# A change to a kernel

A Trainium2 kernel in raw Bass. Each change is traced through the code before it is run; then its result is given, and at the end why.

## The inputs

From the reference program:

~~~python
D_MODEL = 1024
BATCH = 1
SEQ = 256
DEPTH = 1
HEAD_DIM = 64
BRANCH_WIDTH = D_MODEL // 2
N_BRANCH = 3
CONV_WIDTH = BRANCH_WIDTH
CONV_K = 3
FOX_HEADS = BRANCH_WIDTH // HEAD_DIM
SWA_HEADS = BRANCH_WIDTH // HEAD_DIM
SWA_KV_HEADS = 2
SWA_GROUP = SWA_HEADS // SWA_KV_HEADS
WINDOW = 128
BLOCK = 128
N_BUCKETS = 32
MAX_DISTANCE = WINDOW
MEM_LEN = 256
X_HEADS = 4
X_HEAD_DIM = D_MODEL // X_HEADS
_FF_RAW = -(-8 * D_MODEL // 3)
D_FF = -(-_FF_RAW // 256) * 256
IN_COLS = (3 * CONV_WIDTH + 3 * FOX_HEADS * HEAD_DIM + FOX_HEADS
           + (SWA_HEADS + 2 * SWA_KV_HEADS) * HEAD_DIM + N_BRANCH * D_MODEL)
RMS_EPS = 1e-6
NEG_INF = -1e30
HG_HEADS = 8
HG_KEY_DIM = 128
HG_VAL_DIM = D_MODEL // HG_HEADS
HG_KEY = HG_HEADS * HG_KEY_DIM
HG_VAL = HG_HEADS * HG_VAL_DIM
HG_CHUNK = 64
SG_GROUPS = 8
SG_GROUP_DIM = 64
SG_WIDTH = SG_GROUPS * SG_GROUP_DIM
SG_CHUNK = 128
FFN_HIDDEN = ((8 * D_MODEL // 3 + 255) // 256) * 256
PLE_DIM = 256
EPS = 1e-6
def setup_inputs(seed=0):
    out = dict(first_inputs(seed))
    for name, value in second_inputs(seed + 1).items():
        if name != "x":
            out[name + "_2"] = value
    return out
def setup_inputs(seed=0):
    import zlib
    import numpy as np
    out = dict(_drawn_inputs(seed))
    spreads = {}
    factors = {'sink': 7.578,
     'xattn_norm_g': 4.187,
     'mem_norm_g': 2.726,
     'hg_norm_2': 2.713,
     'sg_ln_g_2': 2.677,
     'sg_ln_b_2': 5.68}
    for name, (base, spread) in spreads.items():
        noise = np.random.default_rng([zlib.crc32(name.encode()), seed]).standard_normal(out[name].shape)
        drawn = base * np.exp(spread * noise) if base else spread * noise
        out[name] = jnp.asarray(drawn.astype(out[name].dtype))
    for name, factor in factors.items():
        out[name] = (out[name] * factor).astype(out[name].dtype)
    return out
~~~

## The kernel

This version passes the check below. Parts that the changes do not touch are left out, as marked.

~~~python
import numpy as np
import concourse.bass as bass
from concourse import mybir
F32 = mybir.dt.float32
F32R = mybir.dt.float32r
U8 = mybir.dt.uint8
ALU = mybir.AluOpType
ACT = mybir.ActivationFunctionType
X_AXIS = mybir.AxisListType.X
P = 128
T = 256
EPS = 1e-6
# ... lines 13 to 27 left out
def constants():
# ... lines 29 to 43 left out
    small = np.zeros((32, 768), np.float32)
    small[:, 0:384] = (np.arange(32)[:, None] == bucket[None, :]) & inside[None, :]
    small[0:8, 384:768] = np.where(inside, 0.0, NEG)[None, :]
    return {"c_big": big, "c_masks": masks, "c_small": small}
class Signal:
    def __init__(self, nc, name):
        self.sem, self.n, self.at = nc.alloc_semaphore(name), 0, {}
        self.counted = False
    def up(self, what):
        self.n += 1
        assert self.at.get(what, self.n) == self.n, what
        self.at[what] = self.n
        return self.sem, 1
    def on(self, what):
        return self.sem, self.at[what] if self.counted else 1
# ... lines 59 to 61 left out
    def then_inc(self, *_):
        return self
# ... lines 64 to 68 left out
def build(nc, d, out):
    def at(name, shape, dt, kb):
        return nc.alloc_sbuf_tensor_at(name, shape, dt, offset=BASE + int(kb * KB))
# ... lines 72 to 74 left out
    def sem(name):
        return nc.alloc_semaphore(name)
# ... lines 77 to 91 left out
    X = at("xres", [P, 8, T], F32, 96)
# ... lines 93 to 115 left out
    YH = at("y_hi", [P, 12, T], F32R, 104)
    YL = at("y_lo", [P, 12, T], F32R, 116)
    bias = at("bias", [P, 8, 256], F32, 128)
    Lb = [at(f"lb{i}", [P, 384], F32, 136 + 1.5 * i) for i in range(3)]
    PT = [at(f"pt{i}", [P, 384], F32, kb) for i, kb in enumerate((140.5, 142, 203, 204.5))]
    small = at("small", [32, 768], F32, 120)
    bt = at("bt", [8, 384], F32, 124)
# ... lines 123 to 129 stand in the diff
    xL = [at(f"xl{i}", [P, 2, T], F32, 192 + 2 * i) for i in range(2)]
    xPT = [at(f"xpt{i}", [P, 2, T], F32, 196 + 2 * i) for i in range(2)]
    OX = (at("ox_hi", [P, 8, T], F32R, 104), at("ox_lo", [P, 8, T], F32R, 112))
    PR = pair("pr", 22, 104)
    silu = [at(f"silu{i}", [P, 2, T], F32, 148 + 2 * i) for i in range(4)]
    prod = [at(f"prod{i}", [P, 2, T], F32, 156 + 2 * i) for i in range(4)]
# ... lines 136 to 184 left out
    st = sc[:, 176:188]
    mv = sc[:, 188:192]
    var = sc[:, 96:98]
    banks = [nc.alloc_psum_tensor(f"ps{i}", [P, 1024], F32) for i in range(4)]
    Sb = [banks[2][:, 0:512], banks[2][:, 512:1024]]
# ... lines 190 to 195 stand in the diff
    def by_rows(s):
        return banks[s][:, :].rearrange("p (t n) -> p t n", t=2)
    ENDS = [(0, 0, 512), (1, 0, 256), (1, 256, 512)]
    def end_at(end):
        return (banks[0][:, 0:512], banks[0][:, 512:768], banks[2][:, 0:256])[end]
# ... lines 201 to 205 left out
        return mg[:, :, 512 * g:512 * g + 512]
    def rows4(R, nm=4):
        return R[:, :].unsqueeze(1).broadcast_to([P, nm, T])
    def g_col(name, k):
        return GC[:, G_AT[name] + k:G_AT[name] + k + 1]
# ... lines 211 to 217 stand in the diff
    def signal(name):
        signals.append(Signal(nc, name))
        return signals[-1]
    unit_done, half_done = signal("pe_unit"), signal("pe_half")
    pe_turn, pe_sum, pe_score, pe_val = (signal(f"pe_{n}") for n in ("turn", "sum", "score", "value"))
    hi_done, a_split, a_evac, a_stat, a_soft, a_mix = (signal(f"act_{n}") for n in (
        "hi", "split", "evac", "stat", "soft", "mix"))
    p_pad = signal("pool_pad")
    lo_done, v_split, v_evac, v_stat, v_soft, v_mix = (signal(f"dve_{n}") for n in (
# ... lines 227 to 345 left out
    def sync(e):
# ... lines 347 to 358 left out
        x_v = d["x"].rearrange("a (t p) n -> p (a t) n", p=P)
        m_v = d["mem"].rearrange("a (t p) n -> p (a t) n", p=P)
        e.dma_start(ident[:, :], d["c_big"][:, 0:128]).then_inc(s_id, 16)
        e.dma_start(x_tm[:, :, 0:256], x_v[:, :, 0:256]).then_inc(s_x[0], 16)
        fetch(0)
        e.dma_start(x_tm[:, :, 256:512], x_v[:, :, 256:512]).then_inc(s_x[1], 16)
        fetch(1)
        e.dma_start(x_tm[:, :, 512:1024], x_v[:, :, 512:1024]).then_inc(s_x[2], 16)
        e.dma_start(small[:, :], d["c_small"]).then_inc(s_small, 16)
# ... lines 368 to 390 left out
        e.wait_ge(s_scr, 16)
        for g in range(8):
            e.dma_start(bias[16 * g:16 * g + 16, :, :],
                        bass.AP(scratch, 127 - 16 * g, [[383, 16], [16 * 384, 8], [1, 256]])).then_inc(s_bias, 16)
        fetch_for("svf", "sq", "cc")
        e.dma_start(mk[:, :, :], d["c_masks"].rearrange("p (l n) -> p l n", l=5)).then_inc(s_mk, 16)
# ... lines 397 to 405 stand in the diff
            fetch_for_pair(e, fetch, "mo", k)
        fetch_for("mk0", "mk1", "xq0", "xq1", "mv0", "mv1")
        for k in range(2):
            fetch_for_pair(e, fetch, "xo", k)
        def gating_loads():
            e.wait_ge(*v_split.on(("ox", 3)))
# ... lines 412 to 431 left out
        e.wait_ge(*v_split.on(("ao", 1, 1)))
# ... lines 433 to 446 left out
    def tensor(e):
# ... lines 448 to 454 left out
        def unit(name, i, H, s, ready=None, free=None, K=8, nm=4, width=P, off=0):
# ... lines 456 to 463 left out
            if k0 + nk == K:
                tiles.sort()
            last_wait = None
            for at_, (m, kk) in enumerate(tiles):
# ... lines 468 to 471 left out
                for j, (a, b) in enumerate(((wh, hi_x), (wh, lo_x), (wl, hi_x))):
                    mm = e.matmul(ps[0:width, m * T:(m + 1) * T], a[:, kk, m * width:(m + 1) * width], b[:, off + k, :],
                                  start=k == 0 and j == 0 and m % 2 == 0, stop=k == K - 1 and j == 2,
# ... lines 475 to 477 left out
                elif k == K - 1 and m == 1:
                    mm.then_inc(*half_done.up((name, 0)))
        def piece(name, H, s, ready=None, free=None, K=8, last=False, middle=None, direct=(), early=None):
            last_wait = None
            for n, k0, nk in U[name]:
# ... lines 483 to 487 left out
                if last and k0 + nk == K:
                    tiles.sort()
                for m, kk in tiles:
# ... lines 491 to 496 left out
                    if early is not None and m == 1 and k == K - 4:
                        early()
                    c, at_ = slice(m * P, (m + 1) * P), 512 * m
                    if m in direct:
                        for j, (a, b) in enumerate(((wh, H[0]), (wh, H[1]), (wl, H[0]))):
                            mm = e.matmul(banks[s][:, at_:at_ + T], a[:, kk, c], b[:, k, :], start=k == 0 and j == 0,
                                          stop=k == K - 1 and j == 2, skip_group_check=True)
                    else:
                        e.matmul(banks[s][:, at_:at_ + 512], wh[:, kk, c], H[2][:, :, k, :], start=k == 0, stop=False,
                                 skip_group_check=True)
                        mm = e.matmul(banks[s][:, at_ + T:at_ + 512], wl[:, kk, c], H[0][:, k, :], start=False,
                                      stop=k == K - 1, skip_group_check=True)
                    if last and m == 0 and k == K - 1:
# ... lines 510 to 533 left out
        def both(names, H, ss, ready=None, frees=(None, None), between=None, K=8, **kw):
# ... lines 535 to 539 left out
        def unit_tm(name, i, H, s, free=None, ncol=512, K=8, off=0):
            n, k0, nk = U[name][i]
            wh, wl = weights(n)
            if free is not None:
                e.wait_ge(*free)
            arrived(n)
            for t in range(2):
                for kk in range(nk):
                    k = k0 + kk
                    for j, (a, b) in enumerate(((wh, H[0]), (wh, H[1]), (wl, H[0]))):
                        mm = e.matmul(banks[s][:, t * 512:t * 512 + ncol], b[:, off + k, t * P:(t + 1) * P],
                                      a[:, kk, 0:ncol], start=k == 0 and j == 0, stop=k == K - 1 and j == 2,
                                      skip_group_check=True)
            mm.then_inc(*unit_done.up(("unit", n)))
        def turn(name, src, s, g, free, ks=range(4)):
            if free is not None:
                e.wait_ge(*free)
            for k in ks:
                for t_ in range(2):
                    mm = e.transpose(banks[s][:, k * T + t_ * P:k * T + t_ * P + P],
                                     src[:, t_, (4 * g + k) * P:(4 * g + k + 1) * P], ident[:, :])
                if k % 2:
                    mm.then_inc(*pe_turn.up((name, g, k // 2)))
        def rows_of(name, s, free):
# ... lines 564 to 568 left out
            mm.then_inc(*pe_sum.up(f"rows {name}"))
# ... lines 570 to 630 left out
        e.transpose(banks[3][:, 512:528], g_tm[0:16, :], ident[0:16, 0:16]).then_inc(*pe_turn.up("gains a"))
        e.wait_ge(s_x[0], 16)
        turn("x", x_tm, 1, 0, None, (0, 1))
        keep_busy(4)
        def x_ready(k):
            return v_split.on(("x", k // 2))
# ... lines 637 to 639 left out
        for j, (a, b) in enumerate(((wh, HA[0]), (wh, HA[1]), (wl, HA[0]))):
            if j == 1:
                e.wait_ge(*v_split.on(("x", 0)))
            elif j == 2:
                e.wait_ge(*lo_done.on(n))
            for k in range(2):
                if j == 0 and k == 1:
                    e.wait_ge(s_x[1], 16)
                    turn("x", x_tm, 1, 0, None, (2, 3))
# ... lines 649 to 656 left out
        turn("x", x_tm, 2, 1, None)
        unit("fq", 1, HA, 0, x_ready)
        e.wait_ge(s_small, 16)
        e.wait_ge(s_rb, 16)
        e.matmul(banks[3][0:8, 0:384], relb, small[:, 0:384], start=True, stop=True).then_inc(*pe_sum.up("rel"))
        unit("fq", 2, HA, 0, x_ready)
        rows_of("x", 3, v_stat.on("bt"))
        unit("fq", 3, HA, 0, x_ready)
# ... lines 665 to 675 stand in the diff
        turn("mem", m_tm, 3, 1, v_split.on(("mem", 1)))
        for i, (n, k0, nk) in enumerate(U["svf"]):
            wh, wl = weights(n)
            if i == 0:
                e.wait_ge(*v_evac.on("fk"))
# ... lines 681 to 688 left out
        def scores(i):
# ... lines 690 to 695 left out
            if i == 0:
                e.wait_ge(*p_pad.on("heads"))
                e.wait_ge(*v_evac.on("fk"))
                e.wait_ge(*a_evac.on(("fv", 1)))
# ... lines 700 to 710 left out
            e.matmul(S[:, P:P + T], qq[:, P:T], kk_[:, 0:T], start=False, stop=True,
                     skip_group_check=True).then_inc(*pe_score.up(("attn", i)))
        def probs(i):
            L = Lb[i % 3]
            e.wait_ge(*v_soft.on(("p", i)))
            if i == 0:
                e.wait_ge(*v_stat.on(("rows", "mem")))
            if i >= 1:
                e.wait_ge(*a_soft.on(("pt", i - 1)))
            for j in range(3):
                mm = e.transpose(Tb[:, j * P:(j + 1) * P], L[:, j * P:(j + 1) * P], ident[:, :])
            mm.then_inc(*pe_turn.up(("attn", i)))
        def values(j):
            e.wait_ge(*a_soft.on(("pt", 4 * j + 3)))
            if j == 2:
                e.wait_ge(*a_evac.on("sv"))
            if j >= 1:
                e.wait_ge(*v_split.on(("y", j - 1)))
# ... lines 729 to 737 left out
            mm.then_inc(*pe_val.up(("attn", j)))
# ... lines 739 to 746 left out
        rows_of("mem", 3, v_split.on(("mem", 3)))
        e.wait_ge(*a_evac.on("sv"))
# ... lines 749 to 751 left out
        mm.then_inc(*pe_turn.up("sk"))
        unit("sq", 1, HA, 0)
        attention(1)
        linear("cc", HA, 1, None, a_evac.on("sv"), lambda i: attention(2 + i))
        linear("cu", HA, 0, None, v_evac.on("sq"), lambda i: attention(4 + i))
        gate_free = (v_evac.on("cc"), a_stat.on(("gate", 0)), v_evac.on("cb"), *(a_stat.on(("gate", g)) for g in (1, 2, 3)))
        for g in range(6):
            for i in range(2):
                unit_tm(f"gate{g}", i, HA, GATE_BANK[g], gate_free[g] if i == 0 else None)
                attention((6 if g == 0 else 8 + 2 * g) + i)
            if g == 0:
                linear("cb", HA, 0, None, v_evac.on("cu"), lambda i: attention(8 + i))
        Y = (YH, YL)
        e.wait_ge(*v_split.on("conv"))
        unit_tm("br00", 0, Y, 2, v_soft.on(("max", 15)), K=4)
        e.wait_ge(*v_split.on(("y", 1)))
# ... lines 768 to 781 stand in the diff
                turn("mg", mg, 3, 1, v_evac.on("br11"))
        both(("mo0", "mo1"), MG, (0, 1), lambda k: v_split.on(("mg", k // 4)),
             (v_evac.on("br10"), v_split.on(("mg", 0))), turn_merged)
        def h_ready(name):
            return lambda k: v_split.on((name, k // 2))
        def x_scores(h):
# ... lines 788 to 790 left out
            if h >= 2:
                e.wait_ge(*a_soft.on(("xexp", h - 2)))
# ... lines 793 to 797 left out
        def x_probs(h):
            e.wait_ge(*v_soft.on(("xp", h)))
            if h >= 1:
                e.wait_ge(*a_soft.on(("xpt", h - 1)))
# ... lines 802 to 805 left out
            mm.then_inc(*pe_turn.up(("cross", h)))
        def x_values(h):
            O = x_out(h)
            e.wait_ge(*a_soft.on(("xpt", h)))
            e.wait_ge(*a_evac.on((f"mv{h // 2}", 1)))
            if h == 2:
                e.wait_ge(*v_split.on(("ox", 0)))
# ... lines 813 to 816 left out
            mm.then_inc(*pe_val.up(("cross", h)))
        def ox_ready(k):
            return v_split.on(("ox", k // 2))
        linear("mk0", MN, 2, None, v_evac.on("br12"))
        linear("mk1", MN, 3, None, v_split.on(("mg", 1)))
# ... lines 822 to 829 left out
        unit_tm("mv0", 0, MN, 1, v_evac.on("xq0"))
# ... lines 831 to 834 left out
        unit_tm("mv0", 1, MN, 1)
        unit_tm("mv1", 0, MN, 0, v_evac.on("xq1"))
# ... lines 837 to 839 left out
        unit_tm("mv1", 1, MN, 0)
        x_probs(3)
        unit("xo0", 0, OX, 1, ox_ready, a_evac.on(("mv0", 1)))
        x_values(2)
        x_values(3)
        unit("xo1", 0, OX, 0, ox_ready, a_evac.on(("mv1", 1)))
        unit("xo0", 1, OX, 1, ox_ready)
        unit("xo1", 1, OX, 0, ox_ready)
        def ffn(b, ss, ready, free_of, sums_bank, sums_free, name):
            def norm_sums():
                column_sums(name, nsq, sums_bank, sums_free, v_stat.on(("fold", name)))
            for i in range(PIECES):
# ... lines 852 to 858 left out
                if b == "a" and i == 3:
# ... lines 860 to 863 left out
                    mm.then_inc(*pe_turn.up("ws"))
                if b == "a" and i == 0:
                    norm_sums()
        def free_a(i):
            if i == 0:
                return v_split.on(("ox", 3)), v_split.on(("ox", 3))
# ... lines 870 to 873 left out
        for i in range(4):
            free = (v_evac.on("ag9"), v_evac.on("au9"), v_stat.on(("ad", 0)), v_stat.on(("ad", 1)))[i]
            piece(f"ad{i}", PR, i % 2, (lambda k: v_split.on(("prod a", k // 2))) if i == 0 else None, free, K=22)
# ... lines 877 to 907 left out
        def mix_values(i):
# ... lines 909 to 912 left out
            e.wait_ge(*a_evac.on((f"zi{i}", 1)))
            e.wait_ge(*(a_evac.on(("zv", 1)) if i == 0 else v_evac.on("bo")))
            for j in range(2):
# ... lines 916 to 923 left out
                mm.then_inc(*pe_val.up(("mix", i, j)))
# ... lines 925 to 993 left out
        mm.then_inc(*pe_turn.up("p"))
# ... lines 995 to 1044 left out
        for i in range(2):
            e.wait_ge(*(a_stat.on(("ln", "post ffn")) if i == 0 else a_evac.on(("pp", 1))))
            for t_ in range(2):
                for k in range(4):
                    mm = e.transpose(banks[(1, 3)[i]][:, 512 * t_ + k * P:512 * t_ + (k + 1) * P],
                                     X[:, 4 * i + k, t_ * P:(t_ + 1) * P], ident[:, :])
            mm.then_inc(*pe_turn.up(("out", i)))
# ... lines 1052 to 1062 left out
    def scalar(e):
        def hi(n):
# ... lines 1065 to 1068 left out
            if n not in ring:
                e.wait_ge(*(v_stat.on(("merged2", 1, 1)) if n == U["ple0"][0][0] else v_split.on(("prod b", PIECES - 1))))
            elif ring.index(n) >= SPLIT:
                e.wait_ge(*unit_done.on(("unit", ring[ring.index(n) - SPLIT])))
            e.activation(h, r, ACT.Copy).then_inc(*hi_done.up(n))
        def hi_quarter(n, j):
# ... lines 1075 to 1079 left out
            mm = e.activation(h[:, c], r[:, c], ACT.Copy)
# ... lines 1081 to 1088 left out
        def scaled_hi(name, H_, g, src2, gain):
            for k in range(2):
                mm = e.activation(H_[0][:, 2 * g + k, :], src2(k), ACT.Copy, scale=gain(2 * g + k))
            mm.then_inc(*a_split.up((name, g)))
        def norm_hi(name, H_, gname, s, g, js=(0, 1)):
            for j in js:
                e.wait_ge(*pe_turn.on((name, g, j)))
                scaled_hi(name, H_, 2 * g + j, lambda k: banks[s][:, (2 * j + k) * T:(2 * j + k + 1) * T],
                          lambda c: g_col(gname, c))
        def rs_tm(name, src, col):
# ... lines 1099 to 1102 left out
            e.activation(sc[:, col:col + 2], sc[:, col:col + 2], ACT.Ln, bias=epsc,
                         scale=1.0 / 1024).then_inc(*a_stat.up(("ln", name)))
            e.wait_ge(*a_stat.on(("ln", name)))
            e.activation(sc[:, col:col + 2], sc[:, col:col + 2], ACT.Exp, bias=zero,
                         scale=-0.5).then_inc(*a_stat.up(("rs", name)))
        def evac_tm(name, s, dst, col=None):
            e.wait_ge(*whole(name))
            for t_ in range(2):
                e.activation(dst(t_), banks[s][:, t_ * 512:t_ * 512 + 512], ACT.Copy,
                             scale=1.0 if col is None else sc[:, col + t_:col + t_ + 1]).then_inc(*a_evac.up((name, t_)))
# ... lines 1113 to 1121 left out
        def inverse_root(name, R, src, ready, scale=1.0 / 1024, bias=epsc):
            e.wait_ge(*ready)
            e.activation(R, src, ACT.Ln, bias=bias, scale=scale).then_inc(*a_stat.up(("ln", name)))
            e.wait_ge(*a_stat.on(("ln", name)))
            e.activation(R, R, ACT.Exp, bias=zero, scale=-0.5).then_inc(*a_stat.up(("r", name)))
# ... lines 1127 to 1133 left out
        e.wait_ge(*pe_turn.on(("x", 0, 0)))
        e.activation(HA[0][:, 0, :], banks[1][:, 0:T], ACT.Copy, scale=g_col("mix_norm_g", 0)).then_inc(
            *a_split.up("first block"))
        e.wait_ge(*loaded[0])
        e.activation(h[:, 0:512], r[:, 0:512], ACT.Copy).then_inc(*a_split.up("first half"))
        e.activation(HA[0][:, 1, :], banks[1][:, T:2 * T], ACT.Copy, scale=g_col("mix_norm_g", 1)).then_inc(
            *a_split.up(("x", 0)))
        e.activation(h[:, 512:1024], r[:, 512:1024], ACT.Copy).then_inc(*hi_done.up(0))
        norm_hi("x", HA, "mix_norm_g", 1, 0, (1,))
        hi(1)
        norm_hi("x", HA, "mix_norm_g", 2, 1)
        hi(2)
# ... lines 1146 to 1151 stand in the diff
        hi(5)
# ... lines 1153 to 1158 stand in the diff
        e.wait_ge(*p_pad.on("heads"))
        for t_ in range(2):
            v_t = banks[2][:, t_ * 512:t_ * 512 + 512].rearrange("p (m u c) -> p m u c", u=2, c=64)
            for u in range(2):
                mm = e.activation(fv[u][:, t_, :, OWN[u]], v_t[:, :, u, :], ACT.Copy, scale=sc[:, 22 + t_:23 + t_])
            mm.then_inc(*a_evac.up(("fv", t_)))
        norm_hi("mem", MN, "mem_norm_g", 3, 1)
        hi(U["svf"][0][0] + 2)
        e.wait_ge(*pe_sum.on("rows x"))
# ... lines 1168 to 1173 stand in the diff
            for u in range(2):
                by_parity = banks[1][:, 512 * t_ + T:512 * t_ + T + 16].rearrange("p (w m u) -> p u w m", w=2, u=2)[:, u]
                e.activation(skf[:, t_, OTHER[u]].rearrange("p (w c) -> p w c", w=2)[:, :, 0:4], by_parity, ACT.Copy,
                             scale=r_t)
            for u in range(2):
                mm = e.activation(sv[u][:, t_, OWN[u]], banks[1][:, 512 * t_ + 64 * u:512 * t_ + 64 * u + 64], ACT.Copy,
                                  scale=r_t)
        mm.then_inc(*a_evac.up("sv"))
# ... lines 1182 to 1185 left out
        e.activation(cA[1][:, :], cA[1][:, :], ACT.Exp, bias=zero, scale=-1.0).then_inc(*a_stat.up("f exp"))
        e.wait_ge(*a_stat.on("f exp"))
        e.activation(cA[1][:, :], cA[1][:, :], ACT.Ln, bias=1.0).then_inc(*a_stat.up("f log"))
        def softmax(i):
# ... lines 1190 to 1192 left out
            if kind != "fox":
                e.activation(mx[:, 4:6], mx[:, 0:2], ACT.Exp, bias=sinkc[:, h:h + 1]).then_inc(*a_soft.up(("sink", i)))
            e.activation(L[:, 0:P], L[:, 0:P], ACT.Exp, bias=mx[:, 0:1], accum_out=mx[:, 2:3])
            e.activation(L[:, P:3 * P], L[:, P:3 * P], ACT.Exp, bias=mx[:, 1:2],
                         accum_out=mx[:, 3:4]).then_inc(*a_soft.up(("exp", i)))
        def gate(i):
# ... lines 1199 to 1202 left out
            for t_ in range(2):
                mm = e.activation(gates[:, i, t_, :], tokens(GATE_BANK[i])[:, t_, :], ACT.Tanh, bias=zero,
                                  scale=sc[:, 24 + t_:25 + t_])
            mm.then_inc(*a_stat.up(("gate", i)))
        def probs(i):
            e.wait_ge(*pe_turn.on(("attn", i)))
            if i >= 4:
                e.wait_ge(*pe_val.on(("attn", i // 4 - 1)))
            e.activation(PT[i % 4][:, :], Tb[:, 0:384], ACT.Copy).then_inc(*a_soft.up(("pt", i)))
        def y_hi(j):
            e.wait_ge(*pe_val.on(("attn", j)))
            e.activation(YH[:, 4 + 2 * j:6 + 2 * j, :], wide(Ob), ACT.Copy).then_inc(*a_split.up(("y", j)))
# ... lines 1215 to 1224 left out
        for u, a in ((1, 0), (0, 1)):
            r = QUERY_ROWS[u]
            mm = e.activation(fq[u][r, a:4, :], cumc[r, :].unsqueeze(1).broadcast_to([4, 4 - a, T]), ACT.Copy)
# ... lines 1228 to 1238 left out
        for i in range(1, 6):
            for k, (u, _, _) in enumerate(U[f"gate{i}"]):
# ... lines 1241 to 1243 left out
                if i == 2 and k == 0:
                    e.wait_ge(*v_stat.on("conv"))
                    e.activation(YH[:, 0:4, :], cc[:, :, :], ACT.Copy).then_inc(*a_split.up("conv"))
                attention(t)
                t += 1
        for g in range(2):
            if g == 0:
                hi_for("br00")
                gate(5)
# ... lines 1253 to 1263 stand in the diff
                *a_split.up(("mg", g)))
        def add_into(name, gain):
            for g in range(4):
                e.wait_ge(*v_evac.on((name, g)))
                scaled_hi(name, HA, g, lambda k: X[:, 2 * g + k, :], gain)
# ... lines 1269 to 1274 left out
        squares("xattn", X, nsq, lambda g: v_evac.on(("mo", g)))
# ... lines 1276 to 1279 left out
        def x_softmax(h):
# ... lines 1281 to 1283 left out
            for t_ in range(2):
                mm = e.activation(L[:, t_, :], S[:, t_ * T:(t_ + 1) * T], ACT.Exp, bias=mx[:, t_:t_ + 1],
                                  accum_out=mx[:, 2 + t_:3 + t_])
            mm.then_inc(*a_soft.up(("xexp", h)))
        def x_probs(h):
            e.wait_ge(*pe_turn.on(("cross", h)))
            if h >= 2:
                e.wait_ge(*pe_val.on(("cross", h - 2)))
            e.activation(xPT[h % 2][:, :, :], Tb, ACT.Copy).then_inc(*a_soft.up(("xpt", h)))
        def ox_hi(h):
            e.wait_ge(*pe_val.on(("cross", h)))
            e.activation(OX[0][:, 2 * h:2 * h + 2, :], wide(x_out(h)), ACT.Copy).then_inc(*a_split.up(("ox", h)))
# ... lines 1296 to 1320 left out
        def ple(i, s):
            e.wait_ge(*whole(f"ple{i}"))
            e.activation(pp[:, :, 512 * i:512 * i + 512], by_rows(s), ACT.Copy, scale=0.5).then_inc(*a_evac.up(("pp", i)))
        def ffn(b, name, ready, sums_bank, ss):
            def prod_hi(i):
                e.wait_ge(*v_stat.on((f"prod {b}", i)))
                e.activation(PR[0][:, 2 * i:2 * i + 2, :], prod[i % 4][:, :, :],
                             ACT.Copy).then_inc(*a_split.up((f"prod {b}", i)))
            for i in range(PIECES):
# ... lines 1330 to 1332 left out
                if i == 0 and b == "a":
                    squares(name, X, nsq, ready)
# ... lines 1335 to 1339 left out
                e.activation(silu[w][:, :, :], split_sums(ss[2 * (i % 2)])[1], ACT.Copy).then_inc(*a_evac.up(f"{b}g{i}"))
# ... lines 1341 to 1346 left out
                if i >= 4:
                    e.wait_ge(*v_split.on((f"prod {b}", i - 4)))
                e.activation(prod[w][:, :, :], split_sums(ss[2 * (i % 2) + 1])[1], ACT.Copy).then_inc(*a_evac.up(f"{b}u{i}"))
# ... lines 1350 to 1352 left out
        for g in range(4):
            hi_for(f"ad{g}")
            e.wait_ge(*v_stat.on(("ad", g)))
            scaled_hi("ad", HA, g, lambda k: X[:, 2 * g + k, :], lambda c: gg[:, c:c + 1])
            e.activation(nsq[:, 2 * g:2 * g + 2, :], X[:, 2 * g:2 * g + 2, :], ACT.Square).then_inc(
                *a_stat.up(("sq", "final", g)))
            for k in (2 * g, 2 * g + 1):
                mm = e.activation(npre[:, k, :], X[:, k, :], ACT.Square, scale=g_col("final_norm_g", k))
            mm.then_inc(*a_stat.up(("sq", "pre", g)))
        def mix_exps(i, n):
# ... lines 1363 to 1369 left out
            if h == 1:
                e.wait_ge(*v_mix.on(("in ready", i)))
                e.activation(klo, halves(kf[:, :, :], h)[0], ACT.Copy)
                e.activation(kup, halves(kb[:, :, :], h)[1], ACT.Copy).then_inc(*a_mix.up(("k1", i)))
            else:
                e.wait_ge(*v_mix.on(("xf", i, n - 1)))
                e.wait_ge(*pe_score.on(("mix", i, n - 2)))
                e.activation(klo, Xfl, ACT.Exp, bias=zero).then_inc(*a_mix.up(("klo", i, n)))
                e.wait_ge(*v_mix.on(("xb", i, n - 1)))
                e.activation(kup, Xbu, ACT.Exp, bias=zero).then_inc(*a_mix.up(("kup", i, n)))
                e.wait_ge(*v_mix.on(("pf", i, n - 1)))
            e.activation(qup, Pfu, ACT.Exp, bias=zero).then_inc(*a_mix.up(("qup", i, n)))
            if h > 1:
                e.wait_ge(*v_mix.on(("pb", i, n - 1)))
            e.activation(qlo, Pbl, ACT.Exp, bias=zero).then_inc(*a_mix.up(("qlo", i, n)))
        def mix_scores(i, n):
            h = LEVEL[n]
            if h == 0:
# ... lines 1388 to 1390 left out
                e.activation(An[:, :, :], blocks_of(Sb[0], 32), ACT.Copy).then_inc(*a_mix.up(("am", i, n)))
            elif h == 64:
                e.wait_ge(*pe_score.on(("mix", i, n)))
                if i == 1:
                    e.wait_ge(*pe_val.on(("mix", 0, 1)))
# ... lines 1396 to 1398 left out
            elif h == 128:
                for w in range(2):
# ... lines 1401 to 1403 left out
                    e.activation(dst, src, ACT.Copy).then_inc(*a_mix.up(("am", i, n, w)))
        prs = [slice(0, 2), slice(2, 4)]
        B_ = [banks[3][:, 0:512], banks[3][:, 512:1024]]
        def mix_norm(i):
            for j in range(2):
                e.wait_ge(*pe_val.on(("mix", i, j)))
                e.activation(ho[:, prs[j], :], B_[j], ACT.Copy).then_inc(*a_mix.up(("ho", i, j)))
                e.wait_ge(*a_mix.on(("ho", i, j)))
                e.activation(hs[:, prs[j], :], ho[:, prs[j], :], ACT.Square).then_inc(*a_mix.up(("hs", i, j)))
        def mix_out(i):
            for j in range(2):
                e.wait_ge(*pe_sum.on(("mix", i, j)))
                e.activation(hr[:, prs[j], :], B_[j], ACT.Ln, bias=eps4, scale=1.0 / 128).then_inc(*a_mix.up(("ln", i, j)))
# ... lines 1417 to 1419 left out
            for j in range(2):
                k0 = 4 * i + 2 * j
                e.wait_ge(*v_mix.on(("ho", i, j)))
                e.activation(AO[0][:, k0:k0 + 2, :], ho[:, prs[j], :], ACT.Copy, scale=0.5).then_inc(*a_split.up(("ao", i, j)))
        def half_sigmoids(i, j):
# ... lines 1425 to 1431 left out
            e.activation(k_[:, :, :], z_, ACT.Sigmoid, bias=zero, scale=-1.0).then_inc(*a_mix.up(("sig k", i, j)))
            e.activation(g_[:, :, :], z_, ACT.Sigmoid, bias=zero).then_inc(*a_mix.up(("sig", i, j)))
# ... lines 1434 to 1440 left out
        def half_logs(i, j):
# ... lines 1442 to 1444 left out
            e.activation(l_[:, :, :], l_[:, :, :], ACT.Ln, bias=zero, scale=2.0 ** 63).then_inc(*a_mix.up(("logs", i, j)))
            e.activation(x_[:, :, :], x_[:, :, :], ACT.Ln, bias=zero).then_inc(*a_mix.up(("log k", i, j)))
        def tanh_q(i):
            e.wait_ge(*whole(f"hq{i}"))
            e.activation(q_t[:, :, :], wide(banks[1 - i][:, :]), ACT.Tanh, bias=zero, scale=0.5).then_inc(
                *a_mix.up(("tanh q", i)))
        def h2_hi(g):
            e.wait_ge(*whole("fb0") if g >= 2 else unit_done.on(("unit", U["fb0"][0][0])))
            e.wait_ge(*v_stat.on(("h2", g)))
            e.activation(HA[0][:, 2 * g:2 * g + 2, :], h2[:, 2 * g:2 * g + 2, :], ACT.Copy).then_inc(*a_split.up(("h2", g)))
# ... lines 1455 to 1487 left out
        for t_ in range(2):
            e.activation(zv[:, t_, :], banks[3][:, t_ * 512:(t_ + 1) * 512], ACT.Gelu).then_inc(*a_evac.up(("zv", t_)))
        e.wait_ge(*whole("zu"))
        e.activation(zu[:, :, :], wide(banks[0][:, :]), ACT.Gelu).then_inc(*a_evac.up("zu"))
# ... lines 1492 to 1496 left out
        def tanh_zg(i):
# ... lines 1498 to 1500 left out
            e.activation(zt[:, :, :], wide(banks[1][:, :]), ACT.Tanh, bias=zero, scale=0.5).then_inc(
# ... lines 1502 to 1513 left out
        e.activation(var, var, ACT.Ln, bias=epsc).then_inc(*a_stat.up("zv ln"))
        e.wait_ge(*a_stat.on("zv ln"))
        e.activation(var, var, ACT.Exp, bias=zero, scale=-0.5).then_inc(*a_stat.up("zv r"))
# ... lines 1517 to 1532 left out
        e.activation(BO[0][:, :, :], bo[:, :, :], ACT.Copy).then_inc(*a_split.up("bo"))
        tanh_zg(1)
        def tanh_gate(name, gi, s):
            e.wait_ge(*whole(name))
            e.activation(gi, wide(banks[s][:, :]), ACT.Tanh, bias=zero, scale=0.5).then_inc(*a_stat.up(("tanh", name)))
        for i in range(2):
            for k, (u, _, _) in enumerate(U[f"gb{i}"]):
                slot(u, 1, 1 + 2 * i + k)
            e.wait_ge(*(v_split.on("bo") if i == 0 else v_mix.on(("zg", 1))))
# ... lines 1542 to 1567 left out
        def evac_pieces(name, square_name, piece, ss, before, late, direct):
# ... lines 1569 to 1572 left out
            for g in range(3):
# ... lines 1574 to 1577 left out
                e.activation(mix[:, 2 * g:2 * g + 2, :], split_sums(ss[g])[1], ACT.Copy).then_inc(*a_evac.up((name, g)))
# ... lines 1579 to 1585 left out
            for m in range(2):
# ... lines 1587 to 1590 left out
                else:
                    e.activation(mix[:, 6 + m, :], split_sums(ss[3])[1][:, m, :], ACT.Copy).then_inc(
                        *a_evac.up((name, 3, m)))
                    square(6 + m, 1)
        def wo_before(g):
# ... lines 1596 to 1599 left out
            if g == 1:
                e.wait_ge(*pe_turn.on("p"))
                e.activation(PL[0][:, :, :], wide(banks[0][:, 0:512]), ACT.Copy).then_inc(*a_split.up("p"))
# ... lines 1603 to 1612 left out
        def add_normed(name, split_name, s, gain, next_unit, square_name=None):
            inverse_root(name, Rm[:, :], banks[s][:, 0:T], pe_sum.on(("sums", name)))
            for k in range(8):
                e.wait_ge(*v_stat.on((split_name, k)))
                e.activation(HA[0][:, k, :], X[:, k, :], ACT.Copy, scale=gain(k)).then_inc(*a_split.up((split_name, k)))
                if k % 2 == 0:
                    hi_quarter(next_unit, k // 2)
                elif square_name is not None:
                    e.activation(nsq[:, k - 1:k + 1, :], X[:, k - 1:k + 1, :], ACT.Square).then_inc(
# ... lines 1622 to 1631 left out
        e.activation(tg[0][:, :, :], by_rows(2), ACT.Tanh, bias=zero, scale=0.5).then_inc(*a_stat.up(("tg", 0)))
        for end, (t_, a, b) in enumerate(ENDS):
            e.wait_ge(*(half_done.on(("pg1", end)) if end < 2 else whole("pg1")))
            e.activation(tg[1][:, t_, a:b], end_at(end), ACT.Tanh, bias=zero, scale=0.5).then_inc(*a_stat.up(("tg", 1, end)))
# ... lines 1636 to 1639 left out
    def vector(e):
# ... lines 1641 to 1650 left out
        def scaled_lo(name, H_, g, src2, gain):
# ... lines 1652 to 1655 left out
            mm.then_inc(*v_split.up((name, g)))
# ... lines 1657 to 1660 left out
        def split_lo(what, hi, lo_, src, scale=1.0):
            e.wait_ge(*a_split.on(what))
            if scale == 1.0:
                e.tensor_tensor(lo_, src, hi.bitcast(F32), ALU.subtract).then_inc(*v_split.up(what))
            else:
                e.scalar_tensor_tensor(out=lo_, in0=src, scalar=scale, in1=hi.bitcast(F32), op0=ALU.mult,
                                       op1=ALU.subtract).then_inc(*v_split.up(what))
# ... lines 1668 to 1672 left out
        def rows_of(name, R, s):
            e.wait_ge(*pe_sum.on(f"rows {name}"))
            e.tensor_copy(R[:, :], banks[s][:, 0:T]).then_inc(*v_stat.up(("rows", name)))
# ... lines 1676 to 1702 left out
        e.wait_ge(*pe_turn.on("gains a"))
# ... lines 1704 to 1711 left out
        e.tensor_tensor(bt[:, :], banks[3][0:8, 0:384], small[0:8, 384:768], ALU.add).then_inc(*v_stat.up("bt"))
# ... lines 1713 to 1718 left out
        e.wait_ge(*v_stat.on(("rows", "x")))
        evac_heads("fq", 0, fq, 0.125)
        e.wait_ge(*pe_turn.on("gains b"))
# ... lines 1722 to 1741 left out
        e.wait_ge(*pe_turn.on("sk"))
# ... lines 1743 to 1752 left out
        def softmax(i, meanwhile=None):
# ... lines 1754 to 1759 left out
            else:
                m0, m1 = bias[:, h, P:T], bias[:, h, 0:T]
                e.wait_ge(s_bias, 16 * 8)
                e.wait_ge(s_sink, 16)
            if i >= 3:
                e.wait_ge(*pe_turn.on(("attn", i - 3)))
            e.wait_ge(*pe_score.on(("attn", i)))
# ... lines 1767 to 1777 left out
            e.wait_ge(*a_soft.on(("exp", i)))
# ... lines 1779 to 1806 left out
        def square_rows():
            e.wait_ge(*pe_turn.on("sk"))
# ... lines 1809 to 1844 left out
        def conv_rows():
            e.wait_ge(*v_evac.on("cb"))
            e.tensor_tensor(cc[:, :, :], cc[:, :, :], rows4(Rw), ALU.mult).then_inc(*v_stat.up("conv"))
        def conv_lo():
            split_lo("conv", YH[:, 0:4, :], YL[:, 0:4, :], cc[:, :, :])
# ... lines 1850 to 1874 left out
        def add_half(name, linear, s, i, gain, between=None):
            for j in range(2):
                r = X[:, 4 * i + 2 * j:4 * i + 2 * j + 2, :]
                e.wait_ge(*half(linear, j))
                e.tensor_tensor(r, wide(banks[s][:, 512 * j:512 * j + 512]), r, ALU.add).then_inc(
                    *v_evac.up((name, 2 * i + j)))
            if between is not None:
                lo(between)
            for g in (2 * i, 2 * i + 1):
                e.wait_ge(*v_evac.on((name, g)))
                scaled_lo(name, HA, g, lambda k: X[:, 2 * g + k, :], gain)
# ... lines 1886 to 1892 stand in the diff
        lo_for("mk0")
        fold("xattn", nsq)
        evac("mk0", 2, xK[:, 0:4, :], Rm)
        lo_for("mk1")
        evac("mk1", 3, xK[:, 4:8, :], Rm)
        lo(U["xq0"][0][0] + 2)
# ... lines 1899 to 1908 left out
        def x_scale(h):
            L, mx = xL[h % 2], sc[:, 64 + 8 * (h % 2):72 + 8 * (h % 2)]
            e.wait_ge(*a_soft.on(("xexp", h)))
# ... lines 1912 to 1941 left out
        def ffn(b, name, ss):
            def prod_lo(i):
                split_lo((f"prod {b}", i), PR[0][:, 2 * i:2 * i + 2, :], PR[1][:, 2 * i:2 * i + 2, :], prod[i % 4][:, :, :])
            for i in range(PIECES):
# ... lines 1946 to 1948 left out
                if b == "a" and i == 4:
                    e.wait_ge(*pe_turn.on("ws"))
# ... lines 1951 to 1955 left out
                e.wait_ge(*a_evac.on(f"{b}g{i}"))
# ... lines 1957 to 1964 left out
                e.wait_ge(*a_evac.on(f"{b}u{i}"))
# ... lines 1966 to 1985 left out
        for g in range(4):
# ... lines 1987 to 1989 left out
            x_, (one, two) = X[:, 2 * g:2 * g + 2, :], split_sums(g % 2)
# ... lines 1991 to 1995 left out
            scaled_lo("ad", HA, g, lambda k: X[:, 2 * g + k, :], lambda c: gg[:, c:c + 1])
# ... lines 1997 to 2064 left out
        def mix_scores(i, n):
            if LEVEL[n] == 32:
                e.wait_ge(*mix_taken(i, n - 1))
                if i == 1:
                    e.wait_ge(*pe_val.on(("mix", 0, 1)))
# ... lines 2070 to 2133 left out
        for t_ in range(2):
            e.wait_ge(*a_evac.on(("zv", t_)))
# ... lines 2136 to 2165 left out
        e.wait_ge(*a_evac.on("zu"))
# ... lines 2167 to 2219 left out
        def add_pieces(name, square_name, piece, ss, before, late, direct):
# ... lines 2221 to 2226 left out
            for g in range(3):
                before(g)
                m_ = mix[:, 2 * g:2 * g + 2, :]
                e.wait_ge(*a_evac.on((name, g)))
# ... lines 2231 to 2239 left out
            for m in range(2):
# ... lines 2241 to 2244 left out
                else:
                    e.wait_ge(*a_evac.on((name, 3, m)))
# ... lines 2247 to 2254 left out
        def wo_before(g):
# ... lines 2256 to 2258 left out
            elif g == 1:
                split_lo("p", PL[0][:, :, :], PL[1][:, :, :], wide(banks[0][:, 0:512]))
                x_normed(range(4, 8)).then_inc(*v_stat.up("x2"))
# ... lines 2262 to 2271 left out
        def add_normed(name, split_name, gname, gain):
# ... lines 2273 to 2276 left out
            if name == "post mix":
                e.wait_ge(*v_stat.on("x2"))
            def added(k):
                e.wait_ge(*v_stat.on(("nh", name, k)))
                e.tensor_tensor(X[:, k, :], X[:, k, :], nh[:, k, :], ALU.add).then_inc(*v_stat.up((split_name, k)))
# ... lines 2282 to 2284 left out
            for k in range(8):
# ... lines 2286 to 2290 left out
                e.scalar_tensor_tensor(out=HA[1][:, k, :], in0=X[:, k, :], scalar=gain(k), in1=HA[0][:, k, :].bitcast(F32),
                                       op0=ALU.mult, op1=ALU.subtract).then_inc(*v_split.up((split_name, k)))
# ... lines 2293 to 2300 left out
        for i in range(2):
            c = slice(512 * i, 512 * i + 512)
            e.wait_ge(*pe_turn.on(("out", i)))
            e.wait_ge(*a_evac.on(("pp", i)))
# ... lines 2305 to 2332 left out
    for engine in (sync, tensor, scalar, vector, pool):
# ... lines 2334 to 2373 left out
~~~

## The check

Each version is built for the chip and then run in the instruction-level simulator with its race detector on. The run must end, and the outputs must be finite and agree with the reference within bounds. A version can fail by a data race, a semaphore race, a deadlock, NaN or inf, wrong values, a read of memory that it has not written, or a refusal by the build. The simulator fills memory that was never written with NaN and refuses most reads of bytes that still belong to an earlier tile.

## Change 1, to the kernel above

~~~diff
--- before.py
+++ after.py
@@ -123,7 +123,6 @@
     mg = at("mg", [P, 2, 1024], F32, 184)
     mt = at("mt", [P, 2, 512], F32, 192)
     MG = (at("mg_hi", [P, 8, T], F32R, 128), at("mg_lo", [P, 8, T], F32R, 136))
-    x_tm2 = at("x_tm2", [P, 2, 1024], F32, 196)
     nsq = at("nsq", [P, 8, T], F32, 164)
     nh = at("nh", [P, 8, T], F32, 174)
     xq = at("xq", [P, 8, T], F32, 184)
@@ -190,6 +189,7 @@
     Tb, Ob = banks[3][:, 0:512], banks[3][:, 512:1024]
     scratch = nc.dram_tensor("rel_rows", [8, 16, 384], F32)
     scr = scratch.ap()
+    x_kept = nc.dram_tensor("x_columns", [P, 8 * T], F32).ap().rearrange("p (k t) -> p k t", k=8)
     def split_sums(s):
         two = banks[s][:, :].rearrange("p (m u t) -> p m u t", u=2, t=T)
         return two[:, :, 0, :], two[:, :, 1, :]
@@ -211,7 +211,7 @@
     s_id, s_m, s_x = sem("ld_ident"), [sem("ld_mem0"), sem("ld_mem1")], [sem(f"ld_x{i}") for i in range(3)]
     s_g0, s_g, s_rb, s_m3, s_sink, s_fb, s_mk = (sem(f"ld_{n}") for n in (
         "gain0", "gain", "relb", "m3", "sink", "fbias", "masks"))
-    s_small, s_scr, s_bias, s_x2 = (sem(f"ld_{n}") for n in ("small", "rows", "bias", "x_again"))
+    s_small, s_scr, s_bias, s_x2, s_kept = (sem(f"ld_{n}") for n in ("small", "rows", "bias", "x_again", "x_kept"))
     s_ws, s_bsb, s_lng, s_lnb, s_p, s_out = (sem(f"ld_{n}") for n in ("ws", "bsb", "lng", "lnb", "p", "out"))
     s_raw = [sem(f"ld_raw{i}") for i in range(RAW)]
     signals = []
@@ -397,9 +397,8 @@
         fetch_for("cu", "gate0", "cb")
         for i in range(1, 6):
             fetch_for(f"gate{i}")
-        e.wait_ge(*pe_val.on(("attn", 3)))
-        e.wait_ge(*v_split.on(("y", 3)))
-        e.dma_start(x_tm2[:, :, :], x_v).then_inc(s_x2, 16)
+        e.wait_ge(*v_split.on("conv"))
+        e.dma_start(X[:, :, :], x_kept).then_inc(s_x2, 16)
         for g in range(2):
             fetch_for(f"br{g}0", f"br{g}1", f"br{g}2")
         for k in range(2):
@@ -665,11 +664,13 @@
         e.wait_ge(s_g, 16 * 11)
         e.wait_ge(*v_stat.on("gains a"))
         e.transpose(banks[3][:, 512:512 + G_N], g_tm[0:G_N, :], ident[0:G_N, 0:G_N]).then_inc(*pe_turn.up("gains b"))
+        e.wait_ge(*a_evac.on(("x", 0)))
         unit_in_two("fk", HA, 1, v_split.on(("x", 1)))
         unit("fk", 1, HA, 1)
         e.wait_ge(s_m[0], 16)
         e.wait_ge(*v_stat.on(("rows", "x")))
         turn("mem", m_tm, 3, 0, v_stat.on("gains b"))
+        e.wait_ge(*a_evac.on(("x", 1)))
         unit_tm("fv", 0, HA, 2, v_split.on(("x", 3)))
         unit_tm("fv", 1, HA, 2)
         e.wait_ge(s_m[1], 16)
@@ -768,14 +769,11 @@
         unit_tm("br01", 0, Y, 0, a_stat.on(("gate", 4)), K=4, off=4)
         e.wait_ge(*v_split.on(("y", 3)))
         unit_tm("br02", 0, Y, 1, a_stat.on(("gate", 5)), K=4, off=8)
-        e.wait_ge(s_x2, 16)
-        turn("x2", x_tm2, 3, 0, a_soft.on(("pt", 15)))
-        turn("x2", x_tm2, 2, 1, v_evac.on("br00"))
         unit_tm("br10", 0, Y, 0, v_evac.on("br01"), K=4)
         e.wait_ge(*v_stat.on(("merged", 0)))
         turn("mg", mg, 1, 0, v_evac.on("br02"))
-        unit_tm("br11", 0, Y, 3, a_evac.on(("x2", 0)), K=4, off=4)
-        unit_tm("br12", 0, Y, 2, a_evac.on(("x2", 1)), K=4, off=8)
+        unit_tm("br11", 0, Y, 3, a_soft.on(("pt", 15)), K=4, off=4)
+        unit_tm("br12", 0, Y, 2, v_evac.on("br00"), K=4, off=8)
         def turn_merged(at_):
             if at_ == 0:
                 e.wait_ge(*v_stat.on(("merged", 1)))
@@ -1146,6 +1144,9 @@
         e.wait_ge(*v_stat.on("constants"))
         rs_tm("x", x_tm, 22)
         hi(3)
+        for g in range(2):
+            e.wait_ge(*v_split.on(("x", 2 * g + 1)))
+            e.activation(X[:, 4 * g:4 * g + 4, :], banks[1 + g][:, :], ACT.Copy).then_inc(*a_evac.up(("x", g)))
         hi(4)
         e.wait_ge(*v_stat.on("bt"))
         e.dma_start(scr, bt[:, :].unsqueeze(1).broadcast_to([8, 16, 384])).then_inc(s_scr, 16)
@@ -1153,6 +1154,8 @@
         e.wait_ge(*v_stat.on("lb zero"))
         e.activation(lbm, lbm, ACT.Exp, bias=zero).then_inc(*a_stat.up("lb"))
         hi_for("fk")
+        e.wait_ge(*a_evac.on(("x", 1)))
+        e.dma_start(x_kept, X[:, :, :]).then_inc(s_kept, 16)
         norm_hi("mem", MN, "mem_norm_g", 3, 0)
         hi_for("fv")
         e.wait_ge(*whole("fv"))
@@ -1168,6 +1171,7 @@
         rs_tm("mem", m_tm, 20)
         hi(U["svf"][1][0] + 2)
         e.wait_ge(*whole("svf"))
+        e.wait_ge(s_kept, 16)
         for t_ in range(2):
             r_t = sc[:, 22 + t_:23 + t_]
             e.activation(skt[:, t_, :], banks[1][:, 512 * t_ + P:512 * t_ + T], ACT.Copy, scale=r_t)
@@ -1253,11 +1257,7 @@
                 hi_for("br01", "br02", "br10")
             else:
                 hi_for("br11", "br12")
-            if g == 0:
-                for j in range(2):
-                    e.wait_ge(*pe_turn.on(("x2", j, 1)))
-                    e.activation(X[:, 4 * j:4 * j + 4, :], banks[(3, 2)[j]][:, :], ACT.Copy).then_inc(*a_evac.up(("x2", j)))
-            else:
+            if g == 1:
                 hi(U["mo0"][1][0])
             e.wait_ge(*pe_turn.on(("mg", g, 1)))
             e.activation(MG[0][:, 4 * g:4 * g + 4, :], wide(banks[(1, 3)[g]][:, :]), ACT.Copy, scale=0.5).then_inc(
@@ -1886,7 +1886,7 @@
         lo(U["mo1"][1][0])
         lo(U["mk0"][0][0])
         lo(U["mk0"][1][0])
-        e.wait_ge(*a_evac.on(("x2", 1)))
+        e.wait_ge(s_x2, 16)
         add_half("mo", "mo0", 0, 0, lambda c: g_col("xattn_norm_g", c))
         add_half("mo", "mo1", 1, 1, lambda c: g_col("xattn_norm_g", c))
         e.wait_ge(*v_stat.on(("rows", "mem")))
~~~

### Trace

1. The diff, hunk by hunk.
- `x_tm2` (196–204 KB) is removed.
- `x_kept`, a DRAM tensor of [128, 2048] F32, is added and viewed as p k t with k=8.
- Semaphore `s_kept` is added.
- sync: the waits for `("attn", 3)` and `("y", 3)` and the reload of x become a wait for `v_split "conv"` and a DMA x_kept→X on `s_x2`.
- tensor: waits for `a_evac ("x",0)` before fk (bank pair 1) and `("x",1)` before fv (bank pair 2) are added.
- tensor: the wait on `s_x2` and two `turn("x2")` calls are removed. br11 (banks[3]) now waits for `("pt",15)`, and br12 (banks[2]) for `v_evac br00`.
- scalar: two copies banks[1], banks[2]→X are added after `hi(3)`, then a DMA X→x_kept on `s_kept`, and a wait for it before the sv evacuation. The old x2 copies are removed.
- vector: the wait for `a_evac ("x2",1)` becomes `s_x2` ≥ 16.

2. What do the early copies read? `turn("x", x_tm, 1, 0, None, (0, 1))` and the `(2, 3)` call fill banks[1] with channel blocks 0–3. `turn("x", x_tm, 2, 1, None)` fills banks[2] with blocks 4–7. Block k sits at columns k*256, with tokens t_*128 inside it. The copy for g=0 writes X[:,0:4,:] and for g=1 X[:,4:8,:]. The old copies took the same layout from banks[3] and banks[2] with the same [P,4,256] against [P,1024] operands. The gain enters only on the way to HA, through `scale=g_col(...)`, so PSUM still holds plain x. The values are right.

3. Could the scalar reads collide with another engine in PSUM? The Trainium skill's PSUM page says that two engines, even two readers, collide in one bank and quadrant. The copy for g=0 waits for `v_split ("x",1)`, the last DVE split of banks[1], and g=1 waits for `("x",3)`, the last of banks[2]. The next PE writers are fk into pair 1, now behind `a_evac ("x",0)`, and fv into pair 2, now behind `("x",1)`. The fq units use pair 0. The relb product, the x rows and the gains transpose use pair 3. Those two new waits, with the copies' own waits for `v_split`, close the pairing in both directions. The target of `keep_busy(4)` is not printed, but it is issued before these copies.

4. Can the new waits form a cycle? ACT has already issued every `norm_hi("x", ...)` and hi(0) to hi(3) when it waits for `("x",3)`. DVE needs the a_split values that those produce. The DVE order around the splits is left out. fq needs all four x splits, and its four units are weights 0 to 3, whose hi parts are all issued. No printed line makes split 3 depend on hi(4), fk or the rel DMA. PE waits for `("x",0)` only after fq, and ACT's copies need nothing from fk. The order is acyclic in the printed lines.

5. The store: ACT waits for `a_evac ("x",1)`, the later of two increments from its own queue, so both halves are complete. `e.dma_start(x_kept, X[:, :, :])` moves 128 rows of 8192 bytes from SBUF to DRAM with equal dtypes, which is legal from ACT. It signals 16.

6. The reload must follow the store in DRAM. ACT passes `e.wait_ge(s_kept, 16)`, later issues the copy that raises `a_split "conv"`, and `split_lo("conv", ...)` on DVE waits for that before raising `v_split "conv"`. sync waits for that value and then loads. The full count 16 means that the data landed, as the skill's DMA page states. The chain is s_kept → ACT → DVE → sync, so store and load are ordered.

7. What else lives in X's 96–104 KB between the uses? X is 8*256*4 = 8192 bytes. The allocations at lines 93 to 115 are left out. Could an early buffer there be overwritten? If it is x_tm, PE's transposes have finished, because `norm_hi` waited for `("x",1,1)` before hi(2), and `rs_tm("x", ...)` has passed its squares before the copies. For other tenants no printed line decides. The choice of waits bears on later ones: `s_kept` is taken before the evacuation that raises `a_evac "sv"`. `linear("cc", ..., a_evac.on("sv"), ...)` waits for that, so DVE's first write of `cc`, and then `cu` and `cb`, follows the completed store. That order holds if conv buffers lie there.

8. At the other end, the reload no longer waits for `("attn",3)`. `cc` is last read by ACT's `YH[:, 0:4, :]` copy and DVE's `conv_lo`; `v_split "conv"` covers both. If sv lay in 96–104 KB, the reload could hit `values(3)`, since the old X write came after `("pt",15)`. No printed address places it there. This remains an open exposure, not a finding.

9. Which waits left with the removed transposes? The old br11 was behind `a_evac ("x2",0)`, itself behind `("pt",15)`. Tb is banks[3][:,0:512], last read by ACT's copy of PT 15, now waited for directly. Ob is the other half. Its last readers are `y_hi(3)` and the DVE split, and PE passes `v_split ("y",3)` before br02. For banks[2], br00 was the last writer and `v_evac br00` marks its drain; the scores had ended at `v_soft ("max",15)`. Both banks are free.

10. MG_hi at 128–136 KB overlies `bias`. The ACT copy for g=0 still waits for `pe_turn ("mg",0,1)`, behind `v_stat ("merged",0)`. PE issues that turn after its waits for `("y",3)` and `v_evac br02`, so the last softmax and its reads of bias are behind it. MG_lo at 136–144 KB meets Lb and PT. PE passed `v_split ("y",3)`, after the last values product, so those reads are complete too.

11. sync's `fetch_for` calls for br00 onward no longer stand behind the waits for `("attn", 3)` and `("y", 3)`. The old wait protected 196–204 KB, where PT[2] begins at 203. The br fetches go through the ring of raw slots; the body of `fetch` is not printed, and no printed fetch of br relies on attention. Conv itself needs weights only through cb and precedes br00, and all gate fetches precede the wait. Nothing later in sync feeds conv, so no hang appears.

12. Who reads X first after the reload? DVE's `add_half("mo", ...)` adds into X, now after `s_x2` ≥ 16, the only DMA on that semaphore. ACT's squares wait for `v_evac ("mo", g)`, behind that add. The wait leaves no unloaded bytes readable.

13. Names under the `Signal` rule: `("x", g)` is raised on a_evac once for g=0 and once for g=1, in ACT order. No printed line still asks for `("x2", j)`. Buffer space shrinks and one semaphore is added.

14. Weighing: every printed bank, semaphore and DRAM order closes. The riskiest new access is the reload of X during attention; `e.wait_ge(*v_split.on("conv"))` closes it against the conv buffers, and the hidden tenants of 96–104 KB are what remains. The forecast is that the version passes, with a data race as the main alternative.

Verdict before the run: it passes the check (chance of passing: 76 in 100).

### Result

The version passed the check. It also gave the right result on a Trainium2 chip.

## Why change 1 passed

A near version failed with a data race:

~~~text
PsumBankConflict: PSUM bank conflict (core 0): Activation READ(ps1) and the earlier DVE READ(ps1) both use PSUM bank 3, partitions 0-31, and nothing orders them: the earlier instruction is DVE instruction #11 and engine Activation is only synchronized with DVE instructions through #9.
[cut]
~~~

From that version to this one:

~~~diff
--- before.py
+++ after.py
@@ -1146,4 +1146,5 @@
         hi(3)
         for g in range(2):
+            e.wait_ge(*v_split.on(("x", 2 * g + 1)))
             e.activation(X[:, 4 * g:4 * g + 4, :], banks[1 + g][:, :], ACT.Copy).then_inc(*a_evac.up(("x", g)))
         hi(4)
~~~

The easiest place to break was the new ScalarE copy of x out of PSUM while VectorE may still be reading it. `e.activation(X[:, 4 * g:4 * g + 4, :], banks[1 + g][:, :], ACT.Copy)` spans both 2 KiB banks of a [P, 1024] F32 tensor, and VectorE's low splits of x read the same values.

The copy follows ACT's own `norm_hi` calls, whose waits on `pe_turn` order it after the transposes, not after VectorE's last splits. The line `e.wait_ge(*v_split.on(("x", 2 * g + 1)))` puts it after VectorE's last split of each pair: `("x", 1)` for `banks[1]`, `("x", 3)` for `banks[2]`.

The near version lacks exactly that line. Its message names an ACT read and a DVE read of `ps1`, bank 3, partitions 0-31, with ACT synchronized only through DVE #9 while the reader is #11. That #11 is a low split of blocks 2 and 3 is likely; the split's body is left out. The rule that two engines' reads may also collide stands in the message and on the Trainium skill's PSUM page. A chip run of the near version: not run.

On the other side, the waits for `a_evac.on(("x", 0))` before `fk` and `a_evac.on(("x", 1))` before `fv` hold PE's next writes back.

The trace in hindsight. The forecast was right, and step 3 decided it: it asked about two readers in one PSUM bank and closed the question with the very wait that the near version lacks.

Step 14 ranks the reload of X as the riskiest access, while the near run shows the PSUM read as a real break. Steps 7 and 8 left the tenants of 96 to 104 KB open because lines are left out; the pass settles for the simulator that no unordered access was found there, and the chip result agrees. Step 4 rested on unprinted VectorE order and step 11 on the unprinted body of `fetch`; the run ended, so neither hides a hang in the simulator.

To carry over. When a change adds a ScalarE read of a PSUM tensor that VectorE also reads, check that waits order it against VectorE's reads in each bank, one way or the other, since two reads can conflict as well, and that the next PE writer is ordered after the new read.
